# A change to a kernel

A Trainium2 kernel in raw Bass. Each change is traced through the code before it is run; then its result is given, and at the end why.

## The inputs

From the reference program:

~~~python
D_MODEL = 1024
BATCH = 1
SEQ = 256
DEPTH = 2
HEAD_DIM = 64
H_A = 4
H_B = 4
H_C = 8
D_MIX = (H_A + H_B + H_C) * HEAD_DIM
IDX_HEADS = 8
IDX_DIM = 64
TOPK_MAX = 256
DILATIONS = ((128, 1), (512, 4), (2048, 16))
Q_BLOCK = 128
D_FF = 2816
N_MOD = 9
IN_COLS = 3 * D_MIX + IDX_HEADS * IDX_DIM + IDX_DIM + IDX_HEADS
EPS = 1e-6
kernel_name = 'hybrid_dsa_stickbreak_dilated_macaron_adaln'
_drawn_inputs = setup_inputs
def setup_inputs(seed: int = 0) -> dict:
    key = jax.random.key(seed)
    ks = jax.random.split(key, 24)
    f32 = jnp.float32
    L, D = DEPTH, D_MODEL
    def nrm(k, shape, scale):
        return jax.random.normal(k, shape, f32) * scale
    def gain(k, shape):
        return 1.0 + 0.05 * jax.random.normal(k, shape, f32)
    return {
        'x': nrm(ks[0], (BATCH, SEQ, D), 1.0),
        'c': nrm(ks[1], (BATCH, D), 1.0),
        'w_ada': nrm(ks[2], (L, D, N_MOD * D), 0.5 * D ** -0.5),
        'b_ada': nrm(ks[3], (L, N_MOD * D), 0.02),
        'norm_ffn1': gain(ks[4], (L, D)),
        'w_gate1': nrm(ks[5], (L, D, D_FF), D ** -0.5),
        'w_up1': nrm(ks[6], (L, D, D_FF), D ** -0.5),
        'w_down1': nrm(ks[7], (L, D_FF, D), D_FF ** -0.5),
        'norm_mix': gain(ks[8], (L, D)),
        'w_in': nrm(ks[9], (L, D, IN_COLS), D ** -0.5),
        'qn_a': gain(ks[10], (L, HEAD_DIM)),
        'kn_a': gain(ks[11], (L, HEAD_DIM)),
        'qn_c': gain(ks[12], (L, HEAD_DIM)),
        'kn_c': gain(ks[13], (L, HEAD_DIM)),
        'g_out': gain(ks[14], (L, D_MIX)),
        'w_out': nrm(ks[15], (L, D_MIX, D), D_MIX ** -0.5),
        'norm_ffn2': gain(ks[16], (L, D)),
        'w_gate2': nrm(ks[17], (L, D, D_FF), D ** -0.5),
        'w_up2': nrm(ks[18], (L, D, D_FF), D ** -0.5),
        'w_down2': nrm(ks[19], (L, D_FF, D), D_FF ** -0.5),
    }
def setup_inputs(seed=0):
    import zlib
    import numpy as np
    out = dict(_drawn_inputs(seed))
    spreads = {}
    factors = {'norm_ffn1': 3.479,
     'qn_a': 6.543,
     'kn_a': 7.548,
     'qn_c': 5.5,
     'kn_c': 6.939,
     'norm_ffn2': 4.286}
    for name, (base, spread) in spreads.items():
        noise = np.random.default_rng([zlib.crc32(name.encode()), seed]).standard_normal(out[name].shape)
        drawn = base * np.exp(spread * noise) if base else spread * noise
        out[name] = jnp.asarray(drawn.astype(out[name].dtype))
    for name, factor in factors.items():
        out[name] = (out[name] * factor).astype(out[name].dtype)
    return out
~~~

## The kernel

This version passes the check below. Parts that the changes do not touch are left out, as marked.

~~~python
from contextlib import ExitStack
import numpy as np
import concourse.bass as bass
from concourse import mybir
F32 = mybir.dt.float32
F32R = mybir.dt.float32r
BF16 = mybir.dt.bfloat16
I32 = mybir.dt.int32
ALU = mybir.AluOpType
ACT = mybir.ActivationFunctionType
AX_X = mybir.AxisListType.X
P = 128
HD = 64
H_A, H_B, H_C, H_I = 4, 4, 8, 8
# ... lines 15 to 18 left out
CW = 256
NSLOT = 3
N_MOD = 9
GRP = 4
def slopes():
    n = H_A + H_C
    every = np.exp2(np.float32(-8.0) * np.arange(1, n + 1, dtype=np.float32) / np.float32(n))
    return [float(s) for i, s in enumerate(every) if i % 3 == 2], [float(s) for i, s in enumerate(every) if i % 3 != 2]
def build(nc, x, c, w_ada, b_ada, norm_ffn1, w_gate1, w_up1, w_down1, norm_mix, w_in, qn_a, kn_a, qn_c, kn_c,
          g_out, w_out, norm_ffn2, w_gate2, w_up2, w_down2, out):
    _, S, D = x.shape
    L = w_in.shape[0]
    FF = w_gate1.shape[2]
    KT = D // P
    TT = S // P
    NF = FF // CW
    FT = FF // P
    HALF = 512
# ... lines 37 to 42 left out
    NC = len(CHUNKS)
    NORMED = [n for n, (k, _) in enumerate(CHUNKS) if k in ("ka", "qa", "kc", "qc")]
    GAIN = {"qa": 0, "ka": 1, "qc": 2, "kc": 3}
    OUT_CHUNKS = [(0, 1), (1, 1), (2, 1), (3, 1), (4, 2), (6, 2)]
    U_FFN = (0, NF + NC // NSLOT + len(OUT_CHUNKS) // NSLOT)
    U_IN = NF
    U_OUT = NF + NC // NSLOT
    U_LAYER = U_FFN[1] + NF
    ADA_L = N_MOD * D // CW
    AHEAD = 2 * D // CW
# ... lines 53 to 59 stand in the diff
    v_gate2, v_up2, v_down2 = map(wide, (w_gate2, w_up2, w_down2))
    v_in, v_out, v_ada = map(wide, (w_in, w_out, w_ada))
    x_v = x.rearrange("b (t p) d -> p (b t) d", p=P)
    out_v = out.rearrange("b (t p) d -> p (b t) d", p=P)
    ctx = ExitStack()
    with ctx:
        def sb(name, shape, dt=F32):
            return ctx.enter_context(nc.sbuf_tensor(name, shape, dt))
        def sem(name):
            return ctx.enter_context(nc.semaphore(name))
        raws = sb("raw", [P, NSLOT, 8 * CW])
        raw = [raws[:, k, :] for k in range(NSLOT)]
        whi = [sb(f"whi{k}", [P, 8 * CW], F32R) for k in range(NSLOT)]
        wlo = [sb(f"wlo{k}", [P, 8 * CW], F32R) for k in range(NSLOT)]
        ada = sb("ada", [P, 2, KT, CW])
        xs = sb("xs", [P, TT, D])
        xn = sb("xn", [P, TT, D])
        hTf = sb("hTf", [P, KT, S])
        hhi = sb("hhi", [P, KT, S], F32R)
        hlo = sb("hlo", [P, KT, S], F32R)
        gate = sb("gate", [P, D])
        room = sb("room", [P, 24, S])
        sqr = sb("sqr", [P, 2, S])
        rqk = sb("rqk", [P, 2, S])
        selb = sb("selb", [P, P + S])
        kiT = sb("kiT", [P, S])
        wi = sb("wi", [P, TT, H_I])
        aliA = sb("aliA", [P, H_A, S])
        aliC = sb("aliC", [P, H_C, S])
        causal = sb("causal", [P, S])
        strictT = sb("strictT", [P, S], BF16)
        ident = sb("ident", [P, P])
        ones = sb("ones", [P, P])
# ... lines 93 to 95 left out
        LGs = sb("LG", [P, 8 * S])
        LG = [LGs[:, k * 4 * S:(k + 1) * 4 * S] for k in range(2)]
        pT = sb("pT", [P, 3, GRP, P])
        eb = sb("eb", [P, GRP * (S + P)])
# ... lines 100 to 102 left out
        cT = sb("cT", [P, KT])
        acc = sb("acc", [P, 2, CW])
        modc = sb("modc", [P, (N_MOD + 2) * KT])
        biasL = sb("biasL", [P, N_MOD, KT])
        cols = sb("cols", [P, L, KT, 13])
        colL = sb("colL", [P, KT, 13])
        qkg = sb("qkg", [P, L, 4])
        qkgL = sb("qkgL", [P, 4])
        modAB = sb("modAB", [P, 2 * KT])
        ss = sb("ss", [P, TT, 4])
# ... lines 113 to 119 left out
        heads = room[:, 0:16, :]
        vs = room[:, 16:24, :].rearrange("p (t k) s -> p t (k s)", t=TT)
        qk1, qcT, kcT, qbT, kbT = (heads[:, a:b, :] for a, b in ((0, 4), (4, 8), (8, 12), (12, 14), (14, 16)))
        modB, modA = modAB[:, 0:KT], modAB[:, KT:2 * KT]
# ... lines 124 to 133 stand in the diff
        guf = eb[:, 2 * S:4 * S]
        zf = hTf[:, :, :].rearrange("p k s -> p (k s)")
        z0 = zf[:, 0:GRP * S].rearrange("p (h s) -> p h s", h=GRP)
# ... lines 137 to 151 stand in the diff
        raw_full = [sem(f"raw_full{k}") for k in range(NSLOT)]
# ... lines 153 to 159 stand in the diff
        modc_read = sem("modc_read")
        gate_done = sem("gate_done")
        gate_read = sem("gate_read")
        bias_full = [sem(f"bias_full{k}") for k in range(2)]
        x_in = sem("x_in")
        rows_in = sem("rows_in")
        gains_in = sem("gains_in")
# ... lines 167 to 169 left out
        silu_c = sem("silu_c")
# ... lines 171 to 174 left out
        tp_done = sem("tp_done")
        hTf_ready = sem("hTf_ready")
        mods_ready = sem("mods_ready")
        hhi_ready = sem("hhi_ready")
        h_ready = sem("h_ready")
        out_done = sem("out_done")
        g_done = sem("g_done")
        silu_ready = sem("silu_ready")
# ... lines 183 to 187 left out
        x_ready = sem("x_ready")
        proj_done = sem("proj_done")
        proj_act = sem("proj_act")
        proj_dve = sem("proj_dve")
        sq_ready = sem("sq_ready")
# ... lines 193 to 215 left out
        TPB = ((PS[4], PS[5]), (PS[6], PS[7]))
# ... lines 217 to 229 left out
        def chunk_cols(w, n=CW):
            return w[:, :].rearrange("p (k n) -> p k n", k=8)[:, :, 0:n]
        def at_cols(start, n):
            return slice(start, start + n) if isinstance(start, int) else bass.ds(start, n)
        def turn(l, n):
            return l * U_LAYER + n
        def copied(n):
            return sum(m not in NORMED for m in range(n + 1))
        def nth(l, per_layer, n):
            return l * per_layer + n
# ... lines 240 to 245 left out
        NB = 3
# ... lines 247 to 250 left out
        def _(sp):
# ... lines 252 to 260 left out
            def fill(slot, use, dst, src, waited=False):
                if not waited:
                    sp.wait_ge(split_done[slot], use + 1)
                sp.dma_start(dst, src).then_inc(raw_full[slot], 16)
            def gate_up(use, k0, f0, wg, wu):
                fill(0, use, chunk_cols(raw[0]), wg[:, at_cols(k0, KT), at_cols(f0, CW)])
                fill(1, use, chunk_cols(raw[1]), wu[:, at_cols(k0, KT), at_cols(f0, CW)])
# ... lines 268 to 272 left out
            def ffn(l, base, wg, wu, wd, *gates):
                with sp.Fori(0, NF - 1) as i:
                    use, f0, r0 = (sp.snap(v) for v in (i + turn(l, base), i * CW + CW, i * 2 + l * FT))
                    down(use, r0, wd)
                    gate_up(sp.snap(use + 1), l * KT, f0, wg, wu)
# ... lines 278 to 285 stand in the diff
                k_in = l * KT
                for n, (kind, part) in enumerate(CHUNKS):
                    w = HD + H_I if kind == "ki" else CW
                    col = at[kind] + part * CW
                    if n == QA - 1:
                        for m in (QA - 1, QA):
                            sp.wait_ge(split_done[m % NSLOT], turn(l, U_IN + m // NSLOT) + 1)
# ... lines 293 to 301 left out
            for t in range(TT):
                sp.wait_ge(x_ready, NB * TT * L + t + 1)
                sp.dma_start(out_v[:, t, :], xs[:, t, :]).then_inc(x_out, 16)
            sp.wait_ge(x_out, 16 * TT)
        @block.gpsimd
        def _(pool):
            def fill(slot, turn_, row, col):
                pool.wait_ge(ada_used[slot], turn_)
                pool.dma_start(ada[:, slot, :, :], v_ada[:, row, col]).then_inc(ada_full[slot], 16)
# ... lines 311 to 320 stand in the diff
                    for k in range(2):
                        fill(k, ada_turn(l, k, i + 1), bass.ds(rows_l, KT), bass.ds(i * (2 * CW) + (AHEAD + k) * CW, CW))
                for n in range(MID):
# ... lines 324 to 331 left out
        def _(act):
            act.wait_ge(c_in, 16)
            act.activation(cT[:, :], cT[:, :], ACT.Silu).then_inc(silu_c, 1)
            def split_hi(slot, use, pieces=None):
                act.wait_ge(raw_full[slot], (use + 1) * 16)
                if pieces is None:
                    pieces = [(whi[slot][:, :], raw[slot][:, :])]
                for dst, src in pieces:
                    last = act.activation(dst, src, ACT.Copy)
                last.then_inc(hi_full[slot], 1)
            def root(t, counts):
                act.drain()
                for a, b in ((0, 1),) if len(counts) == 1 else ((0, 2), (2, 3)):
                    act.activation(rs[:, t, a:b], ss[:, t, a:b], ACT.Ln, scale=1.0 / counts[a], bias=eps[:, :])
                act.drain()
                act.activation(rs[:, t, 0:len(counts)], rs[:, t, 0:len(counts)], ACT.Exp, scale=-0.5).then_inc(rs_ready, 1)
            def boundary(l, n, x_done):
                for t in range(TT):
                    act.wait_ge(x_ready, x_done + t + 1)
                    act.activation(xn[:, t, :], xs[:, t, :], ACT.Square, accum_out=ss[:, t, 0:1])
# ... lines 352 to 362 stand in the diff
                for t in range(TT):
                    act.wait_ge(tp_done, nth(l, 4 * 2 * TT, (NORM_AT[n] * TT + t) * 2 + 1))
                    for k in range(4):
                        dst, src = hTf[:, k, t * P:(t + 1) * P], TPB[t][0][:, k * P:(k + 1) * P]
                        if n < 3:
                            act.activation(dst, src, ACT.Identity, scale=modA[:, k:k + 1], bias=modB[:, k:k + 1])
                        else:
                            act.activation(dst, src, ACT.Identity, scale=colL[:, k, 12:13])
# ... lines 371 to 381 stand in the diff
                    act.activation(guhi[:, ft * S:(ft + 1) * S], guf[:, ft * S:(ft + 1) * S], ACT.Copy).then_inc(guhi_ready, 1)
# ... lines 383 to 389 stand in the diff
            def mix_split(l, n):
                slot = n % NSLOT
                pieces = None
# ... lines 393 to 398 left out
            def evacuate(l, n):
# ... lines 400 to 402 left out
                if n in NORMED:
                    act.activation(sqr[:, :, :], bank[:, :].rearrange("p (a s) -> p a s", a=2), ACT.Square).then_inc(sq_ready, 1)
                    return
                both = bank[:, :].rearrange("p (a s) -> p a s", a=2)
# ... lines 407 to 439 left out
            def copy_pT(l, job, *blocks):
                for b in blocks:
                    n = TRS.index((job, b))
                    act.wait_ge(tr_done, nth(l, len(TRS), n + 1))
                    act.activation(pT[:, n % 3, :, :], TR_BANK[n][:, :].rearrange("p (h t) -> p h t", h=GRP), ACT.Copy).then_inc(pT_ready, 1)
            def softplus_log(l, st):
                z, e = ((z0, e0), (z1, e1))[st]
                act.wait_ge(pair_read, nth(l, 8, PAIR_READS.index(f"Z{st}") + 1))
                act.activation(e, z, ACT.Abs)
                act.drain()
                act.activation(e, e, ACT.Exp, scale=-1.0)
                act.drain()
                act.activation(e, e, ACT.Ln, bias=1.0).then_inc(ln_ready, 1)
            def stick_exps(l):
                for j in range(3):
# ... lines 455 to 464 stand in the diff
                    if n >= 2 and n - 2 in NORMED:
                        inv_rms(l, n - 2)
                    if n >= 1:
# ... lines 468 to 515 left out
        def _(dve):
            for k in range(NSLOT):
                dve.sem_inc(split_done[k], 1)
            dve.memset(zero16[:, :], 0.0)
            dve.memset(ones[:, :], 1.0)
            dve.memset(heads1[:, :], 0.0)
            dve.memset(eps[:, :], EPS)
# ... lines 523 to 528 stand in the diff
            dve.tensor_scalar(strictT[:, :], strict_i, 0.0, NEG, ALU.is_le, ALU.mult)
            dve.tensor_scalar(dm4, disti, DILATIONS[1][1] - 1, None, ALU.bitwise_and)
            dve.tensor_scalar(dm16, disti, DILATIONS[2][1] - 1, None, ALU.bitwise_and)
            dve.tensor_copy(distf, disti)
            dve.drain()
# ... lines 534 to 537 left out
            dve.drain()
            dve.tensor_tensor(tmpf, tmpf, maskC, ALU.add)
            dve.drain()
            dve.scalar_tensor_tensor(tmpf, distf, float(DILATIONS[0][0]), tmpf, ALU.is_le, ALU.add)
            dve.drain()
            dve.tensor_tensor(tmpf, tmpf, ge0, ALU.mult)
            dve.drain()
            dve.tensor_scalar(maskC, tmpf, 0.0, NEG, ALU.is_equal, ALU.mult)
            for m in (2, 3):
                dve.drain()
# ... lines 548 to 563 stand in the diff
                    if k == 0:
                        dve.tensor_scalar(sums, chunks[:, :, k, :], cT[:, 0:1], None, ALU.mult)
                    else:
                        last = dve.scalar_tensor_tensor(sums, chunks[:, :, k, :], cT[:, k:k + 1], sums, ALU.mult, ALU.add)
                    if k < KT - 1:
# ... lines 569 to 578 stand in the diff
                weigh_rows(sums, ada[:, slots[0]:slots[-1] + 1, :, :])
                for slot in slots:
                    dve.drain().then_inc(ada_used[slot], 1)
            def weigh_mid(l, m):
                sums = acc[:, m:m + 1, :] if m < 2 else held[:, 0:CW].rearrange("p (a n) -> p a n", a=1)
                weigh_ada([ada_turn(l, m % 2, NF + m // 2 + 1)], [m % 2], sums)
            def read_modc(done, dst, bank):
                dve.wait_ge(modc_done, done)
                return dve.tensor_copy(dst, bank)
            def open_gate(l, n):
                dve.wait_ge(bias_full[GATE_BIAS[n]], 16 * (l + 1 if n == 1 else nth(l, 2, n // 2 + 1)))
                dve.wait_ge(gate_done, nth(l, NB, n + 1))
                for half in range(2):
                    cut = slice(half * HALF, (half + 1) * HALF)
                    last = dve.tensor_tensor(gate[:, cut], GATES[n][half][:, :], LG[GATE_BIAS[n]][:, cut], ALU.add)
                last.then_inc(gate_read, 1)
            def split_lo(slot, use, pieces=None):
                dve.wait_ge(hi_full[slot], use + 1)
                if pieces is None:
                    pieces = [(wlo[slot][:, :], raw[slot][:, :], whi[slot][:, :])]
                for dst, src, hi in pieces:
                    last = dve.tensor_tensor(dst, src, hi.bitcast(F32), ALU.subtract)
                last.then_inc(split_done[slot], 1)
            def refine(l, n, t, groups, counts):
                dve.wait_ge(rs_ready, nth(l, NN, NORM_AT[n] * TT + t + 1))
                for a, b in ((0, 1),) if groups == 1 else ((0, 2), (2, 3)):
                    dve.tensor_scalar(var[:, t, a:b], ss[:, t, a:b], 1.0 / counts[a], EPS, ALU.mult, ALU.add)
                dve.tensor_tensor(tn[:, t, 0:groups], rs[:, t, 0:groups], rs[:, t, 0:groups], ALU.mult)
                dve.drain()
                dve.tensor_tensor(tn[:, t, 0:groups], tn[:, t, 0:groups], var[:, t, 0:groups], ALU.mult)
                dve.drain()
                dve.tensor_scalar(tn[:, t, 0:groups], tn[:, t, 0:groups], -0.5, 1.5, ALU.mult, ALU.add)
                dve.drain()
                src = xs if n < 3 else xn
                for cut, g in (((0, HALF), 0), ((HALF, D), 0)) if n < 3 else (((0, 256), 0), ((256, 512), 1), ((512, D), 2)):
                    last = dve.tensor_scalar(xn[:, t, cut[0]:cut[1]], src[:, t, cut[0]:cut[1]], rs[:, t, g:g + 1], tn[:, t, g:g + 1], ALU.mult, ALU.mult)
                    if cut[1] in (HALF, D):
                        last.then_inc(xn_ready, 1)
            def transposed(l, n, gain, shift):
                for t in range(TT):
                    dve.wait_ge(tp_done, nth(l, 4 * 2 * TT, (NORM_AT[n] * TT + t) * 2 + 2))
                    bank = TPB[t][1]
                    for k in range(4):
                        last = dve.tensor_scalar(hTf[:, 4 + k, t * P:(t + 1) * P], bank[:, k * P:(k + 1) * P], gain[:, 4 + k:5 + k],
# ... lines 623 to 630 stand in the diff
                    dve.tensor_tensor(hlo[:, :, tok], hTf[:, :, tok], hhi[:, :, tok].bitcast(F32), ALU.subtract).then_inc(h_ready, 1)
            def modulation(l, n, sums):
                dve.drain()
                if n == 1:
                    dve.wait_ge(modc_done, MODC_PRE + nth(l, MODC_L, 1))
# ... lines 636 to 649 stand in the diff
                    open_gate(l, n)
                dve.drain()
                for t in range(TT):
                    dve.wait_ge(d_done, nth(l, NB * TT, n * TT + t + 1))
                    for half in range(2):
                        cut = slice(half * HALF, (half + 1) * HALF)
                        dve.tensor_tensor(xn[:, t, cut], DB[2 * t + half][:, :], gate[:, cut], ALU.mult)
                    dve.drain()
                    if n == 1:
                        dve.tensor_tensor(xs[:, t, :], xs[:, t, :], xn[:, t, :], ALU.add).then_inc(x_ready, 1)
                    else:
                        dve.scalar_tensor_tensor(xs[:, t, :], xn[:, t, :], 0.5, xs[:, t, :], ALU.mult, ALU.add).then_inc(x_ready, 1)
            def ffn_step(l, which, i, ahead, after, weighs=True):
                base = turn(l, U_FFN[which])
                n = i + nth(l, 2 * NF, which * NF)
                if which == 0:
                    weigh_ada([i + ada_turn(l, k, 1) for k in range(2)], [0, 1],
                              held[:, at_cols(i * (2 * CW), 2 * CW)].rearrange("p (a n) -> p a n", a=2))
                elif weighs:
                    weigh_ada([i + ada_turn(l, 0, NF + 2 + 1)], [0], held[:, at_cols(i * CW + CW, CW)].rearrange("p (a n) -> p a n", a=1))
                dve.wait_ge(hi_full[2], i + (base + 1))
                dve.tensor_tensor(wlo[2][:, 0:D], raw[2][:, 0:D], whi[2][:, 0:D].bitcast(F32), ALU.subtract)
                dve.wait_ge(silu_ready, n + 1)
                for ft in range(2):
                    cut = slice(ft * S, (ft + 1) * S)
                    dve.wait_ge(u_done, n * 2 + ft + 1)
                    dve.tensor_tensor(guf[:, cut], silu[:, cut], (UB0, UB1)[ft][:, 0:S], ALU.mult).then_inc(gu_ready, 1)
                    dve.wait_ge(guhi_ready, n * 2 + ft + 1)
                    dve.tensor_tensor(gulo[:, cut], guf[:, cut], guhi[:, cut].bitcast(F32), ALU.subtract).then_inc(gulo_ready, 1)
                    if ft == 0:
                        dve.tensor_tensor(wlo[2][:, D:2 * D], raw[2][:, D:2 * D], whi[2][:, D:2 * D].bitcast(F32), ALU.subtract).then_inc(split_done[2], 1)
                if after is not None:
                    split_lo(0, i + after if ahead else after)
                if ahead:
                    split_lo(1, i + after)
# ... lines 685 to 701 left out
            def head_norm(l, n):
# ... lines 703 to 707 left out
                both = lambda a: a.rearrange("p (a s) -> p a s", a=2)
# ... lines 709 to 761 left out
            def read_out(l, job):
# ... lines 763 to 774 left out
                else:
                    dve.tensor_tensor(dst.rearrange("p (h d) -> p h d", h=GRP), src.rearrange("p (h d) -> p h d", h=GRP),
                                      rsm[:, j, :].unsqueeze(2).to_broadcast([P, GRP, HD]), ALU.mult).then_inc(o_read, 1)
            def stick_logits(l, st):
                z = (z0, z1)[st]
                w = S - st * P
                dve.wait_ge(pair_done, nth(l, len(PAIRS), PAIRS.index(f"Z{st}") + 1))
# ... lines 782 to 785 left out
            def softplus(l, st):
                z, e = ((z0, e0), (z1, e1))[st]
                dve.wait_ge(ln_ready, nth(l, 2, st + 1))
                dve.scalar_tensor_tensor(e, z, 0.0, e, ALU.max, ALU.add).then_inc(log1m_ready, 1)
            def minus_cum(l):
                for j in range(3):
# ... lines 792 to 818 stand in the diff
                mix_split(l, 1)
# ... lines 820 to 825 stand in the diff
                        open_gate(l, 1)
                        off = 6 * KT
                        read_modc(MODC_PRE + nth(l, MODC_L, 2), modc[:, off:off + 12], PS[1][:, 0:12]).then_inc(modc_read, 1)
                    if n in (1, 2):
                        weigh_mid(l, n - 1)
                    if n == 4:
                        off = (AHEAD + 2 * NF) * CT
                        read_modc(MODC_PRE + nth(l, MODC_L, 3), modc[:, off:off + 2 * CT], PVB[:, 0:2 * CT])
                    if n == 4:
# ... lines 835 to 897 left out
        def _(pe):
# ... lines 899 to 909 left out
            def sum_ada(ready, slots, bank, at_=0, sums=acc):
                pe.wait_ge(acc_ready, ready)
                for slot in slots:
                    for j in range(CT):
                        last = pe.matmul(bank[:, at_:at_ + 1], sums[:, slot, j * P:(j + 1) * P], ones[:, 0:1], start=True, stop=True)
# ... lines 915 to 927 stand in the diff
                    last = pe.matmul(bank[:, j:j + 1], held[:, at_ + j * P:at_ + (j + 1) * P], ones[:, 0:1], start=True, stop=True)
                last.then_inc(modc_done, 1)
            def spread_gate(l, n, *halves):
                pe.wait_ge(acc_ready, nth(l, ACC_L, ACC_PRE + (2, NF, NF + MID + 3)[n]))
                for half in halves:
                    at_ = GATE_HELD[n] + half * HALF
# ... lines 934 to 936 left out
            def turn_h(l, n):
                for t in range(TT):
                    for half in range(2):
                        pe.wait_ge(xn_ready, nth(l, 2 * NN, (NORM_AT[n] * TT + t) * 2 + half + 1))
                        for k in range(4):
                            kk = half * 4 + k
                            last = pe.transpose(TPB[t][half][:, k * P:(k + 1) * P], xn[:, t, kk * P:(kk + 1) * P], ident[:, :])
                        last.then_inc(tp_done, 1)
            def wait_high(l, n, t=TT - 1):
                pe.wait_ge(hhi_ready, nth(l, NN, NORM_AT[n] * TT + t + 1))
            def wait_low(l, n, t=TT - 1):
                pe.wait_ge(h_ready, nth(l, NN, NORM_AT[n] * TT + t + 1))
            def by_high(l, n, ps, wh, wl):
                for k in range(KT):
                    pe.matmul(ps, wh[:, k, :], hhi[:, k, :], start=k == 0, stop=False)
                    pe.matmul(ps, wl[:, k, :], hhi[:, k, :], start=False, stop=False)
                wait_low(l, n)
# ... lines 954 to 967 stand in the diff
                    for k in range(KT):
                        last = three((UB0, UB1)[ft][:, 0:S], wh[:, k, ft * P:(ft + 1) * P], wl[:, k, ft * P:(ft + 1) * P],
                                     hhi[:, k, :], hlo[:, k, :], k == 0, k == KT - 1)
                    last.then_inc(u_done, 1)
                if is_last:
                    pe.wait_ge(silu_ready, n + 1)
# ... lines 974 to 987 left out
                pe.wait_ge(split_done[2], use + 2)
# ... lines 989 to 995 left out
                        down(1, t, False)
            def ffn(l, which):
                for b in range(4):
# ... lines 999 to 1005 stand in the diff
                kind, part = CHUNKS[n]
                slot = n % NSLOT
                bank = PROJ[n % 3]
                pe.wait_ge(split_done[slot], turn(l, U_IN + n // NSLOT) + 2)
                if n >= 3:
                    if n - 3 in NORMED:
                        pe.wait_ge(proj_dve, nth(l, len(NORMED), NORMED.index(n - 3) + 1))
# ... lines 1013 to 1016 left out
                wh, wl = chunk_cols(whi[slot]), chunk_cols(wlo[slot])
# ... lines 1018 to 1022 left out
                else:
                    for ct in range(1 if kind == "ki" else 2):
# ... lines 1025 to 1027 left out
                        for k in range(KT):
                            cut = slice(ct * P, (ct + 1) * P)
# ... lines 1030 to 1058 left out
            def relevance(l, j):
# ... lines 1060 to 1063 left out
                heads = {0: range(8), 1: range(4), 2: range(4, 8)}[j]
# ... lines 1065 to 1083 left out
            def cumulate(l):
# ... lines 1085 to 1087 left out
                for j in range(2):
                    hs = slice(2 * j, 2 * j + 2)
                    both = CUM[j][:, :].rearrange("p (h s) -> p h s", h=2)
# ... lines 1091 to 1106 left out
            def values(l, job):
# ... lines 1108 to 1113 left out
                else:
                    pe.wait_ge(pT_ready, nth(l, len(TRS), TRS.index((job, t)) + 1))
# ... lines 1116 to 1118 left out
                    pe.wait_ge(o_read, nth(l, len(PVS), last_in_bank(PV_BANK, n)))
                for h in range(GRP):
                    for b in range(t + 1):
                        last = pe.matmul(PV_BANK[n][:, h * HD:(h + 1) * HD], probs(b, h), vs[:, b, off + h * HD:off + (h + 1) * HD],
# ... lines 1123 to 1137 stand in the diff
                ffn(l, 0)
                sum_held(nth(l, ACC_L, ACC_PRE + 6), D, 2 * KT, PS[6])
                turn_h(l, 1)
                spread_gate(l, 1, 0, 1)
                sum_held(nth(l, ACC_L, ACC_PRE + NF), 4 * D, 12, PS[1])
                wait_high(l, 1)
                for n in range(NC):
                    project(l, n)
                    if n == 3:
                        pe.wait_ge(gate_read, nth(l, NB, 2))
                        for m in range(2):
                            last = sum_ada(nth(l, ACC_L, ACC_PRE + NF + m + 1), [m], PVB, m * CT)
                        last.then_inc(modc_done, 1)
# ... lines 1151 to 1235 left out
~~~

## The check

Each version is built for the chip and then run in the instruction-level simulator with its race detector on. The run must end, and the outputs must be finite and agree with the reference within bounds. A version can fail by a data race, a semaphore race, a deadlock, NaN or inf, wrong values, a read of memory that it has not written, or a refusal by the build. The simulator fills memory that was never written with NaN and refuses most reads of bytes that still belong to an earlier tile.

## Change 1, to the kernel above

~~~diff
--- before.py
+++ after.py
@@ -53,7 +53,7 @@
     MID = ADA_L - 3 * NF
     CT = CW // P
     assert MID == 3 and KT * N_MOD == ADA_L * CT
-    ADA_PRE = 1
+    ADA_PRE = 0
     ADA_TURNS = (NF + 2 + NF, NF + 1)
     wide = lambda w: w.rearrange("l (k p) n -> p (l k) n", p=P)
     v_gate, v_up, v_down = map(wide, (w_gate1, w_up1, w_down1))
@@ -124,10 +124,13 @@
         held = room[:, :, :].rearrange("p k s -> p (k s)")
         GATE_HELD = (0, 3 * D, 0)
         GATE_BIAS = (0, 1, 0)
-        pre_ada = [ada[:, 0:1, :, :], ada[:, 1:2, :, :]] + [heads[:, 8 * k:8 * k + 8, :].unsqueeze(1) for k in range(2)] \
-            + [LGs[:, :].rearrange("p (a k n) -> p a k n", a=1, k=KT), hTf[:, :, :].unsqueeze(1)] + [ada[:, 0:1, :, :], ada[:, 1:2, :, :]]
-        WEIGHED = (1, 3, 5, 7)
-        pre_acc = {1: acc[:, 0:1, :], 3: acc[:, 1:2, :], 5: gate[:, 0:CW].unsqueeze(1), 7: gate[:, CW:2 * CW].unsqueeze(1)}
+        pre_heads = [heads[:, 8 * k:8 * k + 8, :] for k in range(2)]
+        pre_ada = {0: ada[:, 0, :, :], 4: ada[:, 1, :, :], 1: pre_heads[0], 5: pre_heads[1],
+                   2: LGs[:, :].rearrange("p (k n) -> p k n", k=KT), 6: ada[:, 0, :, :], 3: ada[:, 1, :, :], 7: pre_heads[0]}
+        WEIGHED = (1, 2)
+        DOTTED = (0, 4, 5, 6, 3, 7)
+        pre_acc = {1: acc[:, 0:1, :], 2: acc[:, 1:2, :]}
+        pre_row = lambda m: eb[0:1, 4 * S + DOTTED.index(m) % 2 * CW:4 * S + (DOTTED.index(m) % 2 + 1) * CW]
         rows = vs[0:N_MOD + 4, :, :]
         score = acc
         silu = eb[:, 0:2 * S]
@@ -137,15 +140,15 @@
         z1 = zf[:, GRP * S:GRP * (S + P)].rearrange("p (h s) -> p h s", h=GRP)
         e0 = eb[:, 0:GRP * S].rearrange("p (h s) -> p h s", h=GRP)
         e1 = eb[:, GRP * S:GRP * (S + P)].rearrange("p (h s) -> p h s", h=GRP)
-        disti, dm4, dm16, strict_i = (eb[:, k * S:(k + 1) * S].bitcast(I32) for k in range(4))
-        upper_i = eb[:, 4 * S:4 * S + P].bitcast(I32)
-        distf = xn[:, 0, 0:S]
-        ge0 = xn[:, 0, S:2 * S]
-        tmpf = xn[:, 0, 2 * S:3 * S]
-        maskC = xn[:, 0, 3 * S:4 * S]
+        pT_ = pT[:, :, :, :].rearrange("p a h t -> p (a h t)")
+        disti, dm4, dm16, strict_i, upper_i = (pT_[:, k * S:(k + 1) * S].bitcast(I32) for k in range(5))
+        upper_i = upper_i[:, 0:P]
+        distf, maskC, ge0, tmpf = selb[:, 0:S], sqr[:, 0, :], rqk[:, 0, :], rqk[:, 1, :]
         PS = [ctx.enter_context(nc.psum_tensor(f"bank{i}", [P, HALF], F32)) for i in range(8)]
         DB = PS[0:4]
         GB, UB0, UB1, SB_ = PS[4], PS[5], PS[6], PS[7]
+        PRE_SUMS = (PS[3], PS[5], PS[6], PS[3])
+        PRE_ROWS = (PS[1], PS[2])
         PROJ = [PS[0], PS[1], PS[7]]
         EVEN, ODD, SSB, TRB, PVB = PS[3], PS[4], PS[2], PS[5], PS[6]
         CUM = (PS[2], PS[0], PS[1])
@@ -153,7 +156,16 @@
         hi_full = [sem(f"hi_full{k}") for k in range(NSLOT)]
         split_done = [sem(f"split_done{k}") for k in range(NSLOT)]
         ada_full = [sem(f"ada_full{k}") for k in range(2)]
-        pre_full = [sem(f"pre_full{m}") for m in range(6)]
+        pre_full = {m: sem(f"pre_full{m}") for m in pre_ada}
+        pre_used = sem("pre_used")
+        row_done = sem("row_done")
+        row_read = sem("row_read")
+        raw_h = sem("raw_h")
+        sums_done = sem("sums_done")
+        first_h = sem("first_h")
+        first_hi = sem("first_hi")
+        first_lo = sem("first_lo")
+        gate_first = sem("gate_first")
         ada_used = [sem(f"ada_used{k}") for k in range(2)]
         acc_ready = sem("acc_ready")
         modc_done = sem("modc_done")
@@ -278,8 +290,10 @@
                 for n in gates:
                     gate_bias(l, n)
                 down(turn(l, base) + (NF - 1), l * FT + (NF - 1) * 2, wd)
-            sp.wait_ge(ada_full[0], 16)
-            gate_up(0, 0, 0, v_gate, v_up)
+            sp.wait_ge(pre_full[1], 16)
+            fill(0, 0, chunk_cols(raw[0]), v_gate[:, 0:KT, 0:CW])
+            sp.wait_ge(pre_full[3], 16)
+            fill(1, 0, chunk_cols(raw[1]), v_up[:, 0:KT, 0:CW])
             QA = CHUNKS.index(("qa", 0))
             for l in range(L):
                 ffn(l, U_FFN[0], v_gate, v_up, v_down, 0, 1)
@@ -311,10 +325,12 @@
             pool.iota(disti, pattern=[[-1, S]], base=P, channel_multiplier=1).then_inc(iotas, 1)
             pool.iota(strict_i, pattern=[[1, S]], base=0, channel_multiplier=-1).then_inc(iotas, 1)
             pool.iota(upper_i, pattern=[[-1, P]], base=0, channel_multiplier=1).then_inc(iotas, 1)
-            for m in range(6):
-                pool.dma_start(pre_ada[m][:, 0, :, :], v_ada[:, 0:KT, m * CW:(m + 1) * CW]).then_inc(pre_full[m], 16)
-            for k in range(2):
-                fill(k, 1, slice(0, KT), slice((6 + k) * CW, (7 + k) * CW))
+            for m in (0, 4, 1, 5, 2, 6, 3, 7):
+                if m in (6, 3):
+                    pool.wait_ge(row_done, DOTTED.index(0 if m == 6 else 4) + 1)
+                if m == 7:
+                    pool.wait_ge(pre_used, 1)
+                pool.dma_start(pre_ada[m], v_ada[:, 0:KT, m * CW:(m + 1) * CW]).then_inc(pre_full[m], 16)
             for l in range(L):
                 rows_l = l * KT
                 with pool.Fori(0, NF) as i:
@@ -352,11 +368,7 @@
                     root(t, [D])
                 if n in (0, 2):
                     act.preload_act_table(ACT.Silu)
-                if l == 0 and n == 0:
-                    split_hi(0, 0)
                 high_of_h(l, n)
-                if l == 0 and n == 0:
-                    split_hi(1, 0)
             def high_of_h(l, n):
                 if n < 3:
                     act.wait_ge(mods_ready, nth(l, NB, n + 1))
@@ -371,11 +383,15 @@
                     act.drain()
                     act.wait_ge(hTf_ready, nth(l, NN, NORM_AT[n] * TT + t + 1))
                     act.activation(hhi[:, :, t * P:(t + 1) * P], hTf[:, :, t * P:(t + 1) * P], ACT.Copy).then_inc(hhi_ready, 1)
-            def ffn_step(l, which, i, ahead, after):
+            def ffn_step(l, which, i, ahead, after, gated=False):
                 base = turn(l, U_FFN[which])
                 n = i + nth(l, 2 * NF, which * NF)
                 act.wait_ge(g_done, n + 1)
-                act.activation(silu, GB[:, :], ACT.Silu).then_inc(silu_ready, 1)
+                if gated:
+                    act.activation(silu[:, 0:S], GB[:, 0:S], ACT.Silu)
+                    act.activation(silu[:, S:2 * S], SB_[:, 0:S], ACT.Silu).then_inc(silu_ready, 1)
+                else:
+                    act.activation(silu, GB[:, :], ACT.Silu).then_inc(silu_ready, 1)
                 split_hi(2, i + base)
                 for ft in range(2):
                     act.wait_ge(gu_ready, n * 2 + ft + 1)
@@ -383,7 +399,9 @@
                     if after is not None:
                         split_hi(ft, i + after if ahead else after)
             def ffn(l, which, after):
-                with act.Fori(0, NF - 1) as i:
+                if l == 0 and which == 0:
+                    ffn_step(l, which, 0, True, turn(l, U_FFN[which] + 1), True)
+                with act.Fori(1 if l == 0 and which == 0 else 0, NF - 1) as i:
                     ffn_step(l, which, i, True, turn(l, U_FFN[which] + 1))
                 ffn_step(l, which, NF - 1, False, after and turn(l, after))
                 act.preload_act_table_set("natural_log_exp_and_others")
@@ -455,10 +473,42 @@
                     act.wait_ge(zc_ready, nth(l, 3, j + 1))
                     part = z1 if j == 2 else z0[:, 2 * j:2 * j + 2, :]
                     act.activation(part, part, ACT.Exp).then_inc(a_ready, 1)
+            def copy_row(m):
+                act.wait_ge(row_done, DOTTED.index(m) + 1)
+                if m in (6, 3):
+                    act.sem_inc(ada_used[m % 2], 1)
+                act.activation(pre_row(m), PRE_ROWS[DOTTED.index(m) % 2][0:1, 0:CW], ACT.Copy).then_inc(row_read, 1)
+            def first_high(p):
+                act.wait_ge(first_h, p + 1)
+                act.activation(hhi[:, 2 * p:2 * p + 2, :], hTf[:, 2 * p:2 * p + 2, :], ACT.Copy).then_inc(first_hi, 1)
             act.wait_ge(tables, 1)
             act.preload_act_table_set("natural_log_exp_and_others")
+            act.wait_ge(x_in, 16)
+            for t in range(TT):
+                act.activation(xn[:, t, :], xs[:, t, :], ACT.Square, accum_out=ss[:, t, 0:1])
+                root(t, [D])
+            act.preload_act_table(ACT.Silu)
+            copy_row(0)
+            for t in range(TT):
+                for half in range(2):
+                    act.wait_ge(tp_done, 2 * t + half + 1)
+                    act.activation(hTf[:, 4 * half:4 * half + 4, t * P:(t + 1) * P], TPB[t][half][:, :].rearrange("p (k s) -> p k s", k=4),
+                                   ACT.Copy).then_inc(raw_h, 1)
+            copy_row(4)
+            copy_row(5)
+            first_high(0)
+            split_hi(0, 0)
+            first_high(1)
+            copy_row(6)
+            copy_row(3)
+            first_high(2)
+            copy_row(7)
+            first_high(3)
+            act.sem_inc(hhi_ready, TT)
+            split_hi(1, 0)
             for l in range(L):
-                boundary(l, 0, nth(l, NB * TT, 0))
+                if l > 0:
+                    boundary(l, 0, nth(l, NB * TT, 0))
                 ffn(l, 0, U_IN)
                 boundary(l, 1, nth(l, NB * TT, TT))
                 for n in range(NC + 1):
@@ -523,6 +573,7 @@
             dve.drain()
             for k in range(2):
                 dve.memset(heads1[k * HD:(k + 1) * HD, k * HD:(k + 1) * HD], 1.0)
+            dve.sem_inc(x_ready, TT)
             dve.wait_ge(iotas, 3)
             dve.tensor_scalar(ident[:, :], upper_i, 0.0, None, ALU.is_equal)
             dve.tensor_scalar(upper[:, :], upper_i, 0.0, None, ALU.is_ge).then_inc(tables, 1)
@@ -548,16 +599,17 @@
                 dve.tensor_scalar(ge0, tmpf, float(m), float(np.log(m)), ALU.is_equal, ALU.mult)
                 dve.drain()
                 dve.tensor_tensor(maskC, maskC, ge0, ALU.add)
-            dve.drain()
-            s_a, s_c = slopes()
-            for h in range(H_A):
-                dve.scalar_tensor_tensor(aliA[:, h, :], distf, -s_a[h], causal[:, :], ALU.mult, ALU.add)
-            for h in range(H_C):
-                dve.scalar_tensor_tensor(aliC[:, h, :], distf, -s_c[h], maskC, ALU.mult, ALU.add)
+            def alibi(which):
+                s_a, s_c = slopes()
+                if which == 0:
+                    for h in range(H_A):
+                        dve.scalar_tensor_tensor(aliA[:, h, :], distf, -s_a[h], causal[:, :], ALU.mult, ALU.add)
+                else:
+                    for h in range(H_C):
+                        dve.scalar_tensor_tensor(aliC[:, h, :], distf, -s_c[h], maskC, ALU.mult, ALU.add)
             def late_tables():
                 dve.wait_ge(cols_done, 1)
                 dve.tensor_copy(cols[:, :, :, :], PS[0][:, 0:L * KT * 13].rearrange("p (l k m) -> p l k m", l=L, k=KT))
-                dve.wait_ge(gains_in, 8 * 16)
                 dve.drain()
             def weigh_rows(sums, chunks):
                 for k in range(KT):
@@ -569,10 +621,24 @@
                         dve.drain()
                 last.then_inc(acc_ready, 1)
             def weigh_chunk(m):
-                dve.wait_ge(pre_full[m] if m < 6 else ada_full[m - 6], 16)
-                weigh_rows(pre_acc[m], pre_ada[m])
-                if m in (1, 7):
-                    dve.drain().then_inc(ada_used[1], 1)
+                dve.wait_ge(pre_full[m], 16)
+                weigh_rows(pre_acc[m], pre_ada[m].unsqueeze(1))
+                if m == 1:
+                    dve.drain().then_inc(pre_used, 1)
+            def first_pair(p):
+                ks = slice(2 * p, 2 * p + 2)
+                both = lambda a: a.rearrange("p (m k) -> p m k", m=2)
+                dve.wait_ge(sums_done, p + 1)
+                dve.tensor_tensor(both(modAB[:, :])[:, :, ks], both(PRE_SUMS[p][:, 0:4]), biasL[:, 0:2, ks], ALU.add)
+                dve.drain()
+                dve.scalar_tensor_tensor(modA[:, ks], modA[:, ks], 1.0, colL[:, ks, N_MOD], ALU.add, ALU.mult)
+                dve.drain()
+                dve.wait_ge(raw_h, 2 * TT)
+                for k in (2 * p, 2 * p + 1):
+                    last = dve.tensor_scalar(hTf[:, k, :], hTf[:, k, :], modA[:, k:k + 1], modB[:, k:k + 1], ALU.mult, op1=ALU.add)
+                last.then_inc(first_h, 1)
+                dve.wait_ge(first_hi, p + 1)
+                dve.tensor_tensor(hlo[:, ks, :], hTf[:, ks, :], hhi[:, ks, :].bitcast(F32), ALU.subtract).then_inc(first_lo, 1)
             def weigh_ada(turns, slots, sums):
                 for slot, n in zip(slots, turns):
                     dve.wait_ge(ada_full[slot], n * 16)
@@ -623,8 +689,6 @@
                                                  None if shift is None else shift[:, 4 + k:5 + k], ALU.mult,
                                                  **({} if shift is None else {"op1": ALU.add}))
                     last.then_inc(hTf_ready, 1)
-                if l == 0 and n == 0:
-                    split_lo(0, 0)
                 for t in range(TT):
                     dve.wait_ge(hhi_ready, nth(l, NN, NORM_AT[n] * TT + t + 1))
                     tok = slice(t * P, (t + 1) * P)
@@ -636,14 +700,11 @@
                 dve.tensor_tensor(modAB[:, :], sums, biasL[:, 3 * n:3 * n + 2, :].rearrange("p m k -> p (m k)"), ALU.add)
                 dve.drain()
                 dve.scalar_tensor_tensor(modA, modA, 1.0, colL[:, :, N_MOD + n], ALU.add, ALU.mult).then_inc(mods_ready, 1)
-            def boundary(l, n, refined=False):
+            def boundary(l, n):
                 for t in range(TT):
-                    if not refined:
-                        refine(l, n, t, 1, [D])
+                    refine(l, n, t, 1, [D])
                     if n == 1 and t == 0:
                         modulation(l, 1, PS[6][:, 0:2 * KT])
-                if refined:
-                    dve.drain()
                 transposed(l, n, modA, modB)
             def residual(l, n):
                 if n != 1:
@@ -792,27 +853,32 @@
                     part = z1 if j == 2 else z0[:, 2 * j:2 * j + 2, :]
                     dve.wait_ge(cum_done, nth(l, 3, j + 1))
                     dve.tensor_tensor(part, part, CUM[j][:, :].rearrange("p (h s) -> p h s", h=4 if j == 2 else 2), ALU.subtract).then_inc(zc_ready, 1)
+            def layer_columns(l):
+                dve.tensor_copy(colL[:, :, :], cols[:, l, :, :])
+                dve.tensor_copy(biasL[:, :, :], cols[:, l, :, 0:N_MOD].rearrange("p k m -> p m k"))
+                dve.drain()
             dve.wait_ge(silu_c, 1)
-            dve.wait_ge(silu_c, 1)
-            weigh_chunk(1)
-            dve.wait_ge(x_in, 16)
-            dve.sem_inc(x_ready, TT)
-            weigh_chunk(3)
             for t in range(TT):
                 refine(0, 0, t, 1, [D])
             late_tables()
-            weigh_chunk(5)
-            weigh_chunk(7)
+            layer_columns(0)
+            weigh_chunk(1)
+            first_pair(0)
+            split_lo(0, 0)
+            first_pair(1)
+            weigh_chunk(2)
+            first_pair(2)
+            first_pair(3)
+            for done in (hTf_ready, h_ready):
+                dve.sem_inc(done, TT)
+            dve.sem_inc(mods_ready, 1)
+            dve.wait_ge(gains_in, 8 * 16)
             for l in range(L):
-                dve.tensor_copy(colL[:, :, :], cols[:, l, :, :])
-                dve.tensor_copy(biasL[:, :, :], cols[:, l, :, 0:N_MOD].rearrange("p k m -> p m k"))
                 dve.tensor_copy(qkgL[:, :], qkg[:, l, :])
-                if l == 0:
-                    dve.wait_ge(modc_done, 1)
-                    modulation(l, 0, PS[3][:, 0:2 * KT])
-                else:
+                if l > 0:
+                    layer_columns(l)
                     modulation(l, 0, modc[:, N_MOD * KT:(N_MOD + 2) * KT])
-                boundary(l, 0, l == 0)
+                    boundary(l, 0)
                 split_lo(1, turn(l, U_FFN[0]))
                 ffn(l, 0, U_IN)
                 boundary(l, 1)
@@ -820,6 +886,8 @@
                 for n in range(NC + 1):
                     if n >= 2 and n - 2 in NORMED:
                         head_norm(l, n - 2)
+                    if l == 0 and n in (0, 1):
+                        alibi(n)
                     if n + 2 < NC:
                         mix_split(l, n + 2)
                     if n == 0:
@@ -915,13 +983,37 @@
                         at_ += 1
                 return last
             def dot_chunk(m):
-                pe.wait_ge(pre_full[m] if m < 6 else ada_full[m - 6], 16)
+                pe.wait_ge(pre_full[m], 16)
+                n = DOTTED.index(m)
+                if n >= 2:
+                    pe.wait_ge(row_read, n - 1)
+                for k in range(KT):
+                    last = pe.matmul(PRE_ROWS[n % 2][0:1, 0:CW], cT[:, k:k + 1], pre_ada[m][:, k, :], start=k == 0, stop=k == KT - 1)
+                last.then_inc(row_done, 1)
+            def turn_row(m):
+                p = m % 4
+                pe.wait_ge(row_read, DOTTED.index(m) + 1)
                 for j in range(CT):
-                    for k in range(KT):
-                        last = pe.matmul(PS[3][:, m * CT + j:m * CT + j + 1], pre_ada[m][:, 0, k, j * P:(j + 1) * P], cT[:, k:k + 1],
-                                         start=k == 0, stop=k == KT - 1)
-                if m in (0, 6):
-                    last.then_inc(ada_used[0], 1)
+                    at_ = m // 4 * 2 + j
+                    last = pe.matmul(PRE_SUMS[p][:, at_:at_ + 1], pre_row(m)[:, j * P:(j + 1) * P], ones[0:1, 0:1], start=True, stop=True)
+                return last
+            def gate_pair(p):
+                pe.wait_ge(first_hi, p + 1)
+                if p == 0:
+                    pe.wait_ge(split_done[0], 2)
+                wh, wl = chunk_cols(whi[0]), chunk_cols(wlo[0])
+                for low in (False, True):
+                    if low:
+                        pe.wait_ge(first_lo, p + 1)
+                    for ft in range(2):
+                        for k in (2 * p, 2 * p + 1):
+                            ps, cut = (GB, SB_)[ft][:, 0:S], slice(ft * P, (ft + 1) * P)
+                            if low:
+                                last = pe.matmul(ps, wh[:, k, cut], hlo[:, k, :], start=False, stop=k == KT - 1)
+                            else:
+                                pe.matmul(ps, wh[:, k, cut], hhi[:, k, :], start=k == 0, stop=False)
+                                pe.matmul(ps, wl[:, k, cut], hhi[:, k, :], start=False, stop=False)
+                return last
             def sum_held(ready, at_, count, bank):
                 pe.wait_ge(acc_ready, ready)
                 for j in range(count):
@@ -954,14 +1046,15 @@
                 for k in range(KT):
                     last = pe.matmul(ps, wh[:, k, :], hlo[:, k, :], start=False, stop=k == KT - 1)
                 return last
-            def ffn_step(l, which, i, is_last):
+            def ffn_step(l, which, i, is_last, gated=False):
                 use = i + turn(l, U_FFN[which])
                 n = i + nth(l, 2 * NF, which * NF)
-                pe.wait_ge(split_done[0], use + 2)
-                wh, wl = chunk_cols(whi[0]), chunk_cols(wlo[0])
-                for ft in range(2):
-                    last = by_high(l, 2 * which, GB[:, ft * S:(ft + 1) * S], wh[:, :, ft * P:(ft + 1) * P], wl[:, :, ft * P:(ft + 1) * P])
-                last.then_inc(g_done, 1)
+                if not gated:
+                    pe.wait_ge(split_done[0], use + 2)
+                    wh, wl = chunk_cols(whi[0]), chunk_cols(wlo[0])
+                    for ft in range(2):
+                        last = by_high(l, 2 * which, GB[:, ft * S:(ft + 1) * S], wh[:, :, ft * P:(ft + 1) * P], wl[:, :, ft * P:(ft + 1) * P])
+                    last.then_inc(g_done, 1)
                 pe.wait_ge(split_done[1], use + 2)
                 wh, wl = chunk_cols(whi[1]), chunk_cols(wlo[1])
                 for ft in range(2):
@@ -999,7 +1092,9 @@
                     if b == 3:
                         wait_high(l, 2 * which)
                     pe.matmul(DB[b][:, :], zero16[:, :], zero16[:, :].unsqueeze(1).to_broadcast([P, HALF // P, P]), start=True, stop=False)
-                with pe.Fori(0, NF - 1) as i:
+                if l == 0 and which == 0:
+                    ffn_step(l, which, 0, False, True)
+                with pe.Fori(1 if l == 0 and which == 0 else 0, NF - 1) as i:
                     ffn_step(l, which, i, False)
                 ffn_step(l, which, NF - 1, True)
             def project(l, n):
@@ -1123,15 +1218,27 @@
                                          start=(b == 0), stop=(b == t))
                 last.then_inc(pv_done, 1)
             pe.wait_ge(silu_c, 1)
-            for m in range(AHEAD):
-                if m in WEIGHED:
-                    last = sum_ada(WEIGHED.index(m) + 1, [0], PS[3], m * CT, pre_acc[m])
-                    continue
-                if m == 6:
-                    turn_h(0, 0)
-                if m % 2 == 0:
-                    dot_chunk(m)
-            last.then_inc(modc_done, 1)
+            dot_chunk(0)
+            turn_h(0, 0)
+            dot_chunk(4)
+            turn_row(0)
+            turn_row(4).then_inc(sums_done, 1)
+            dot_chunk(5)
+            pe.wait_ge(raw_h, 2 * TT)
+            sum_ada(1, [0], PRE_SUMS[1], 0, pre_acc[1])
+            turn_row(5).then_inc(sums_done, 1)
+            gate_pair(0)
+            dot_chunk(6)
+            sum_ada(2, [0], PRE_SUMS[2], 0, pre_acc[2])
+            turn_row(6).then_inc(sums_done, 1)
+            dot_chunk(3)
+            dot_chunk(7)
+            turn_row(3)
+            turn_row(7).then_inc(sums_done, 1)
+            for p in range(1, 4):
+                last = gate_pair(p)
+            last.then_inc(g_done, 1)
+            pe.sem_inc(modc_done, 1)
             for l in range(L):
                 if l > 0:
                     turn_h(l, 0)
~~~

### Trace

1. Hunks in diff order.
- ADA_PRE goes 1→0. `pre_ada` is remapped over ada, heads, LGs; DOTTED, `pre_row` (eb 1024:1536) and a shorter WEIGHED are added.
- Setup integers move to pT; `distf`, `maskC`, `ge0`, `tmpf` move to selb, sqr, rqk. PRE_SUMS = PS3, 5, 6, 3; PRE_ROWS = PS1, PS2.
- New semaphores; sp waits on pre_full[1] and [3]; pool loads eight chunks in a new order.
- ACT: a gated first FFN step, `copy_row`, `first_high`, manual increments. DVE: `alibi` moves to n = 0, 1 of the mix loop, `first_pair`, `layer_columns`. PE: row dots, `turn_row`, `gate_pair`, loop start 1.

2. Ada turns. `ada_turn` is not printed, but ADA_PRE was 1 while one ada_full per slot preceded the loop, and both drop by one. The first loop fill now asks ada_used 1, given by `act.sem_inc(ada_used[m % 2], 1)` for m=6 after row_done 4 and m=3 after row_done 5. Those are the completions of the PE reads of each slot. `weigh_ada` at i=0 asks ada_full 16, the first loop fill. The counts agree.

3. Buffer reuse by pool. DOTTED indices: 0→0, 4→1, 5→2, 6→3, 3→4, 7→5. Chunk 6 overwrites ada 0 after row_done 1 (dot 0); chunk 3 overwrites ada 1 after row_done 2 (dot 4). Chunk 7 overwrites heads 0:8 after pre_used, which sits on a drain behind `weigh_chunk(1)`. DVE later writes held[0:512] over chunk 7: `first_pair(3)` waited sums_done 4, behind dot 7 on PE.

4. Row banks and row slots. Dot n=2 writes PS1 after row_read 1; n=3 writes PS2 after 2; n=5 after 4. Each waits for the copy two before. Can `copy_row(5)` overwrite eb slot 0 before `turn_row(0)` reads it? It waits row_done 3, and dot 5 is issued after turn_row(0) and (4); the Trainium skill's TensorE page says matmuls complete in program order. Row 3 follows turn_row(5), row 7 follows turn_row(6). eb ends at 1536 and the slots end there.

5. Sums banks. PS3 columns 0:4 serve p=0 and p=3. Turn_row(3) is issued after `gate_pair(0)`, which waits first_hi 1, behind first_h 1, behind the DVE read of PS3. PS5 and PS6 held transposes; `pe.wait_ge(raw_h, 2 * TT)` = 4 precedes both. Columns: chunk 0 to 0,1; chunk 4 to 2,3; `both(...)[:, :, ks]` puts them in modB and modA columns 2p, 2p+1. Correct for p=1 (chunks 1, 5) and p=3 (3, 7).

6. Gate accumulation. GB 0:256 is in PS4 and SB_ 0:256 in PS7, separate banks. k=0 alone has start=True; p=0 adds k=0,1 high then low, p=3 ends at k=7 with stop=True. No other matmul writes PS4 or PS7 meanwhile, so no has_written bit is cleared. Silu reads both halves after g_done 1. whi and wlo are covered by `split_done[0]` 2, hlo by first_lo.

7. Deadlock by hand. PE: dot 0, turn_h (needs DVE refine, needs ACT root after x_in), dot 4, turn_row(0). ACT gives row 0, four raw_h, rows 4 and 5, first_high(0). DVE: weigh 1, pair 0 on sums_done 1, split_lo(0) after ACT split_hi(0), pair 1 on sums_done 2. PE: gate_pair(0), dot 6; ACT copies row 6 after first_high(1), which needs only pair 1. DVE weighs 2, giving acc_ready 2 and sums_done 3. PE dots 3 (row_read 3) and 7 (row_read 4); ACT copies row 3, first_high(2), row 7; sums_done 4 frees pair 3. No cycle. sp waits pre_full 1 and 3, neither dependent on raw[1].

8. Manual increments. `act.sem_inc(hhi_ready, TT)` is a sequencer instruction and may fire before first_high(3) completes; the Trainium skill's PSUM page warns that such an increment is no completion signal. Does PE rely on it? PE already waited first_hi 4 and first_lo 4 in gate_pair(3), so the data are ordered. hTf_ready, h_ready and mods_ready are only kept in count. x_ready is raised early, but ACT's first read of xs waits x_in, and DVE reads behind rs_ready. modc_done keeps its one increment.

9. acc_ready falls from four pre increments to two. ACC_PRE is used but its definition is left out; nothing printed fixes it as 4 rather than the length of WEIGHED. It cannot be charged.

10. DB zeroing hits PS0, 1, 2 before wait_high. All rows were read (turn_row(7) waited row_read 6), and cols in PS0 were copied before first_pair(0). PS3 was read before first_hi 4.

11. Operands and setup. `dot_chunk` is [128,1] by [128,256] to [1,256]; `turn_row` is K=1 to [128,1]; both fp32 with start partition 0. pT holds 1536 columns, the five integer slices use 1280. Setup no longer uses xn, so ACT squaring there is clean. colL and biasL are loaded before pair 0 with a drain; qkgL still follows gains_in.

12. Late alibi. maskC sits in sqr[:, 0] until `alibi(1)` at n=1, and `act.activation(sqr[:, :, :], ...)` runs for NORMED chunks. Can ACT write it first? Project 3 needs mix_split(3), which DVE issues after alibi(1), so chunk 3 onward is ordered. Chunks 0, 1, 2 are released earlier; were one of them normed, the write would be unordered. CHUNKS is left out, so this stays open. selb is free until selection as far as printed, and rqk is no longer read.

13. Forecast: the printed handshakes close with values and counts intact. The riskiest new access is the maskC read from sqr, closed by the mix_split(3) order only if the first three chunks are not normed; second is the unseen ACC_PRE. Neither is shown to fail, so a pass is expected, with a data race as the main alternative.

Verdict before the run: it passes the check (chance of passing: 69 in 100).

### Result

The version passed the check. It also gave the right result on a Trainium2 chip.

## Why change 1 passed

A near version failed with a data race:

~~~text
RaceCondition: Single-core race (core 0)
WRITE(sqr) without proper synchronization with prior op READ(sqr) which is DVE instruction #314, but this WRITE is only synchronized with DVE instructions through #293.
Prior Instruction I-1620 : DVE TensorScalarPtr out=[dt.float32@aliC_set+1792:[[2048, 128], [1, 256]]] in=[dt.float32@selb_set:[[384, 128], [1, 256]], -0.00620078481733799, dt.float32@sqr_set:[[512, 128], [1, 256]]] op0=AluOpType.mult reverse0=False op1=AluOpType.add reverse1=False apply_transpose=False is_tensor_scalar_addr=False is_scalar_tensor_tensor=True is_tensor_tensor_scan=False negate_second_output=False 
[cut]
~~~

From that version to this one:

~~~diff
--- before.py
+++ after.py
@@ -887,4 +887,6 @@
                     if n >= 2 and n - 2 in NORMED:
                         head_norm(l, n - 2)
+                    if l == 0 and n in (0, 1):
+                        alibi(n)
                     if n + 2 < NC:
                         mix_split(l, n + 2)
@@ -893,6 +895,4 @@
                         off = 6 * KT
                         read_modc(MODC_PRE + nth(l, MODC_L, 2), modc[:, off:off + 12], PS[1][:, 0:12]).then_inc(modc_read, 1)
-                    if l == 0 and n in (1, 2):
-                        alibi(n - 1)
                     if n in (1, 2):
                         weigh_mid(l, n - 1)
~~~

The easiest place to break is the late read of `maskC`. It now lives in `sqr[:, 0, :]`, and `alibi(1)` reads it inside the mix loop, where ACT overwrites all of `sqr` with `ACT.Square` for each normed chunk.

The passing version calls `alibi(n)` before `mix_split(l, n + 2)`. So `alibi(1)` at n = 1 stands ahead of `mix_split(l, 3)` on DVE. PE's `project` of chunk 3 waits on `split_done` for that slot, and ACT squares the bank only after the projection. The write is therefore ordered behind the read for chunks 3 and up.

The near version ran `alibi(n - 1)` at n in (1, 2), below `mix_split`. There `alibi(1)` came at n = 2, after the splits of chunks 3 and 4, so their projections could be released before it.

The message names the pair's prior side: DVE #314 reads `sqr_set` and writes `aliC_set+1792`, which is 7 × 256, the last C head. The `sqr` write was ordered only through #293. That it is the square for chunk 3 is likely; the message does not name the chunk. The rule comes from the code's semaphore chain and the message.

`CHUNKS` is left out. The pass indicates that no square of chunks 0 to 2 races with this read.

The trace in hindsight. Step 12 decided it. It found the `maskC` read from `sqr` and closed it by the order "Project 3 needs mix_split(3), which DVE issues after alibi(1)", the order that the near version lacked. 

Step 12 left open whether chunks 0 to 2 are normed, since `CHUNKS` is not printed. The clean race check settles that no unordered square meets the read. Step 9 left `ACC_PRE` open, and the pass settles that its value fits two pre-loop increments. Step 2 rested on the unprinted `ada_turn`, inferring its count from the drop of one on both sides; the pass bears it out. Step 12's `selb` remark held only as far as printed, and no race on it was reported.

To carry over. When setup work is deferred into a pipelined loop and its operand sits in a buffer another engine reuses, find the increment that releases that engine's first write and check that the deferred read is issued before it, and that the increment sits on a compute instruction or a drain of the reading engine, or behind a wait or drain that covers the read.
